# A change to a kernel

A Trainium2 kernel in raw Bass. Each change is traced through the code before it is run; then its result is given, and at the end why.

## The inputs

From the reference program:

~~~python
D_MODEL = 1024
BATCH = 1
SEQ = 512
DEPTH = 2
CTX_LEN = 256
GRID_W = 64
N_MIXERS = 2
N_CONV_LAYERS = (DEPTH + 1) // 2
N_RET_LAYERS = DEPTH // 2
CONV_WIDTH = 31
RET_HEADS = 4
RET_DK = D_MODEL // RET_HEADS
RET_DV = D_MODEL // RET_HEADS
RET_QK = RET_HEADS * RET_DK
RET_V = RET_HEADS * RET_DV
RET_IN = 2 * RET_QK + 3 * RET_V
RET_CHUNK = 128
FFN_DIM = ((8 * D_MODEL // 3 + 127) // 128) * 128
FFN_CONV_WIDTH = 3
ROPE_BASE = 10000.0
NORM_EPS = 1e-6
GN_EPS = 1e-5
kernel_name = "hybrid_conformer_retention_dit"
_drawn_inputs = setup_inputs
def setup_inputs(seed: int = 0) -> dict:
    key = jax.random.key(seed)
    ks = jax.random.split(key, 32)
    f32 = jnp.float32
    d, f = D_MODEL, FFN_DIM
    na, nb = N_CONV_LAYERS, N_RET_LAYERS
    def nrm(k, shape, scale):
        return jax.random.normal(k, shape, f32) * scale
    base_decay = jnp.asarray(np.log(-np.log(1.0 - 2.0 ** (-5.0 - np.arange(RET_HEADS)))), dtype=f32)
    return {
        "x": nrm(ks[0], (BATCH, SEQ, d), 1.0),
        "c": nrm(ks[1], (BATCH, d), 1.0),
        "ctx": nrm(ks[2], (BATCH, CTX_LEN, d), 1.0),
        "c_ctx": nrm(ks[3], (d,), 1.0),
        "ada_w": nrm(ks[4], (DEPTH, d, 6 * d), 0.5 * d ** -0.5),
        "ada_b": nrm(ks[5], (DEPTH, 6 * d), 0.01),
        "norm1_g": 1.0 + nrm(ks[6], (DEPTH, d), 0.02),
        "norm2_g": 1.0 + nrm(ks[7], (DEPTH, d), 0.02),
        "conv_pw1_w": nrm(ks[8], (na, d, 2 * d), d ** -0.5),
        "conv_pw1_b": nrm(ks[9], (na, 2 * d), 0.01),
        "conv_dw_w": nrm(ks[10], (na, CONV_WIDTH, d), CONV_WIDTH ** -0.5),
        "conv_dw_b": nrm(ks[11], (na, d), 0.01),
        "conv_ln_g": 1.0 + nrm(ks[12], (na, d), 0.02),
        "conv_ln_b": nrm(ks[13], (na, d), 0.01),
        "conv_pw2_w": nrm(ks[14], (na, d, d), d ** -0.5),
        "conv_pw2_b": nrm(ks[15], (na, d), 0.01),
        "ret_w_in": nrm(ks[16], (nb, d, RET_IN), d ** -0.5),
        "ret_w_out": nrm(ks[17], (nb, RET_V, d), RET_V ** -0.5),
        "ret_decay_f": base_decay[None, :] + nrm(ks[18], (nb, RET_HEADS), 0.01),
        "ret_decay_b": base_decay[None, :] + nrm(ks[19], (nb, RET_HEADS), 0.01),
        "ret_gn_f": 1.0 + nrm(ks[20], (nb, RET_V), 0.02),
        "ret_gn_b": 1.0 + nrm(ks[21], (nb, RET_V), 0.02),
        "ffn_w_in": nrm(ks[22], (DEPTH, d, 2 * f), d ** -0.5),
        "ffn_dw_w": nrm(ks[23], (DEPTH, FFN_CONV_WIDTH, f), FFN_CONV_WIDTH ** -0.5),
        "ffn_dw_b": nrm(ks[24], (DEPTH, f), 0.01),
        "ffn_w_out": nrm(ks[25], (DEPTH, f, d), f ** -0.5),
        "final_g": 1.0 + nrm(ks[26], (d,), 0.02),
    }
def setup_inputs(seed=0):
    import zlib
    import numpy as np
    out = dict(_drawn_inputs(seed))
    spreads = {}
    factors = {'ada_b': 2.978,
     'norm1_g': 5.068,
     'norm2_g': 6.264,
     'conv_pw1_b': 8.0,
     'conv_dw_b': 8.0,
     'conv_ln_g': 8.0,
     'conv_ln_b': 8.0,
     'conv_pw2_b': 8.0,
     'ret_gn_f': 8.0,
     'ret_gn_b': 8.0,
     'ffn_dw_b': 8.0,
     'final_g': 2.792}
    for name, (base, spread) in spreads.items():
        noise = np.random.default_rng([zlib.crc32(name.encode()), seed]).standard_normal(out[name].shape)
        drawn = base * np.exp(spread * noise) if base else spread * noise
        out[name] = __import__('jax').numpy.asarray(drawn.astype(out[name].dtype))
    for name, factor in factors.items():
        out[name] = (out[name] * factor).astype(out[name].dtype)
    return out
~~~

## The kernel

This version passes the check below. Parts that the changes do not touch are left out, as marked.

~~~python
from contextlib import ExitStack
import concourse.bass as bass
from concourse import mybir
F32 = mybir.dt.float32
F32R = mybir.dt.float32r
ALU = mybir.AluOpType
ACT = mybir.ActivationFunctionType
ds = bass.ds
P = 128
D = 1024
KT = D // P
LAT, CTX = 512, 256
TOK = LAT + CTX
LT, CT = LAT // P, CTX // P
PART = CTX
DEPTH = 2
# ... lines 17 to 32 left out
RING = 4
# ... lines 34 to 47 left out
S_XT = 0
S_PW1 = S_XT + 12
# ... lines 50 to 79 left out
DW_W = 256
FFN_DW_W = 512
GROUP = 4
FIRST_GROUPS = [0, 2, 1, 3]
# ... lines 84 to 91 left out
def backbone(nc, x, c, ctx_tok, c_ctx, ada_w, ada_b, norm1_g, norm2_g, pw1_w, pw1_b, dw_w, dw_b, ln_g, ln_b,
             pw2_w, pw2_b, ret_w_in, ret_w_out, decay_f, decay_b, gn_f, gn_b, ffn_w_in, ffn_dw_w, ffn_dw_b,
             ffn_w_out, final_g, eye, ages, tri_low, tri_up, rope_row, rope_col, token_cols, out):
    with ExitStack() as stack:
        def sb(name, shape, dt=F32, where=stack):
            return where.enter_context(nc.sbuf_tensor(name, shape, dt))
        def sem(name):
            return stack.enter_context(nc.semaphore(name))
        X = sb("X", [P, KT, TOK])
        H_hi = sb("H_hi", [P, KT, TOK], F32R)
        H_lo = sb("H_lo", [P, KT, TOK], F32R)
        w_raw = sb("w_raw", [P, RING, KT * P])
        w_hi = sb("w_hi", [P, RING, KT * P], F32R)
        w_lo = sb("w_lo", [P, RING, KT * P], F32R)
        rstd = sb("rstd", [P, TOK])
        sq = sb("sq", [P, 2, TOK])
        tmp = sb("tmp", [P, 2, TOK])
        par = sb("par", [P, 768])
        ident = sb("ident", [P, P])
        mean_of = sb("mean_of", [P, P])
        eps = sb("eps", [P, 2])
        silu_c = sb("silu_c", [P, KT, 32])
        mod = sb("mod", [P, DEPTH, 48, 2])
        gain = sb("gain", [P, DEPTH, 2, KT, 2])
# ... lines 116 to 141 left out
        with ExitStack() as ph:
            mid_hi = sb("mid_hi", [P, 8, TOK], F32R, ph)
            mid_lo = sb("mid_lo", [P, 8, TOK], F32R, ph)
            m32 = sb("m32", [P, 2, TOK], F32, ph)
# ... lines 146 to 160 left out
        flat_tmp, flat_sq = (a[:].rearrange("p a b -> p (a b)") for a in (tmp, sq))
        upad = [flat_tmp[:, 0:PADW], flat_sq[:, 0:PADW]]
# ... lines 163 to 170 left out
        def ada_row(m):
# ... lines 172 to 174 left out
            return flat_tmp[:, 2 * TOK - GROUP * P:] if beside else ada_row0[:]
        ada_tail = w_raw[:, 2:4, :].rearrange("p s n -> p (s n)").rearrange("p (k n) -> p k n", n=GROUP * P)
# ... lines 177 to 185 left out
        kctx = q_dec.rearrange("p a b -> p (a b)").rearrange("p (d t v) -> p d t v", d=2, t=CT)
        vctx = rot.rearrange("p (t v) -> p t v", t=CT)
        xin = conv[:, :, :].rearrange("p a b -> p (a b)")[:, 0:6 * D].rearrange("p (t d) -> p t d", t=6)
        prow = tmp[:, :, :].rearrange("p a b -> p (a b)")[:, 0:768].rearrange("p (a b) -> p a b", b=P)
        otok = w_raw[:]
        out_rstd = tok_rstd[:, 0:LT]
        tok_std_row = tok_st[:, 0, 0, 0:1]
        ps = stack.enter_context(nc.psum_tensor("ps", [P, 8, 512], F32))
        rstd_rows = ps[:, 4:6, :].rearrange("p a b -> p (a b)")[:, 0:TOK]
        sum_acc, even_acc = ps[:, 3, 0:HALF], ps[:, 4, 0:HALF + 1]
        raw_ready = [sem(f"raw_ready{r}") for r in range(RING)]
        hi_ready = sem("hi_ready")
        lo_ready = sem("lo_ready")
        unit_done = sem("unit_done")
        slot_read = [sem("slot_read0"), sem("slot_read1")]
        par_rows = sem("par_rows")
        tap_rows = sem("tap_rows")
        consts_in = sem("consts_in")
        eye_in = sem("eye_in")
        ages_in = sem("ages_in")
        tokens_in = [sem("tokens_in0"), sem("tokens_in1"), sem("tokens_in2")]
        ada_first_in = [sem(f"ada_first_in{g}") for g in range(4)]
# ... lines 208 to 210 left out
        filled = sem("filled")
        par_T = sem("par_T")
        par_ready = sem("par_ready")
# ... lines 214 to 225 left out
        diag_ready = sem("diag_ready")
        rows_ready = sem("rows_ready")
        xn_ready = sem("xn_ready")
# ... lines 229 to 290 left out
        LATS, CTXS = slice(0, LAT), slice(LAT, TOK)
        FIRST_CTX = [ps[:, 2, 0:CTX], ps[:, 6, 0:CTX]]
        def part(t):
            return slice(t * PART, (t + 1) * PART)
        def groups(both):
            return [(0, LATS), (1, CTXS)] if both else [(0, LATS)]
# ... lines 297 to 311 left out
        def xg(t, j):
            if t:
                return X[:, j, CTXS]
            return m32[:, j // 3, (j % 3) * PART:(j % 3 + 1) * PART] if j < 6 else sq[:, j - 6, CTXS]
# ... lines 316 to 320 left out
            return (PRODS - 2) * b + n - (1 if n < ACT_EVEN else 2)
        def xn(j, cols=slice(0, TOK)):
            return conv[:, j, cols]
        block = stack.enter_context(nc.Block())
        def load_first(eng, m, half):
            rows = slice(half * D // 2, (half + 1) * D // 2)
            g = FIRST_GROUPS[m]
            eng.dma_start(ada_first[m][half], ada_w[0][rows, g * GROUP * P:(g + 1) * GROUP * P]
                          .rearrange("(k p) n -> p k n", p=P)).then_inc(ada_first_in[m], 16)
        @block.sync
        def _(sp):
            for n, (lo, rows, src) in enumerate([
                    (C_COL, 8, c.rearrange("b (t p) -> (b t) p", p=P)),
                    (C_COL + 8, 8, c_ctx.rearrange("(t p) -> t p", p=P)),
                    (0, 96, ada_b.rearrange("l (t p) -> (l t) p", p=P)),
                    (NORM1, 16, norm1_g.rearrange("l (t p) -> (l t) p", p=P)),
                    (NORM2, 16, norm2_g.rearrange("l (t p) -> (l t) p", p=P)),
                    (PW1_B, 16, pw1_b.rearrange("l (t p) -> (l t) p", p=P)),
# ... lines 339 to 346 left out
                    (FFN_DW_W, 66, ffn_dw_w[0].rearrange("k (t p) -> (k t) p", p=P)),
                    (FFN_DW_W + 128, 66, ffn_dw_w[1].rearrange("k (t p) -> (k t) p", p=P))]):
                r0 = lo % P
                sp.dma_start(prow[r0:r0 + rows, lo // P, :], src).then_inc(par_rows if lo < DW_W else tap_rows, 16)
                if n == 0:
                    sp.dma_start(ident[:], eye).then_inc(eye_in, 16)
            for dst, src in ((rrow[:], rope_row), (rcol[:], rope_col), (tcol[:], token_cols),
                             (decay_log[:, 0:HEADS], decay_f.to_broadcast([P, HEADS])),
                             (decay_log[:, HEADS:], decay_b.to_broadcast([P, HEADS]))):
                sp.dma_start(dst, src).then_inc(consts_in, 16)
            def load(unit, r, src):
                if not (isinstance(unit, int) and unit < RING):
                    sp.wait_ge(lo_ready, unit - (RING - 1))
                k = src.shape[0] // P
                sp.dma_start(w_raw[:, r, 0:k * P].rearrange("p (k n) -> p k n", n=P),
                             src.rearrange("(k p) n -> p k n", p=P)).then_inc(raw_ready[r], 16)
            def load_pairs(first, w, half, n):
# ... lines 364 to 368 left out
                with sp.Fori(0, n // 2) as i:
                    body(i)
            def load_cols(first, w, n):
                with sp.Fori(0, n // 2) as i:
# ... lines 373 to 382 left out
            def load_conv(unit):
                if unit < 2 * KT:
                    col = unit // 2 * P + (1 - unit % 2) * D
                    load(unit, unit % RING, pw1_w[0][:, col:col + P])
                else:
                    col = (unit - 2 * KT) * P
                    load(unit, unit % RING, pw2_w[0][:, col:col + P])
            def load_group(m):
                layer, g = (m % 2, m // 2 - 2 + (4 if m % 2 == 0 else 0)) if m < 20 else (1, m - 12)
                for half in range(2):
                    sp.wait_ge(ada_done, 2 * m - 1 + half)
# ... lines 394 to 402 stand in the diff
            load_group(4)
            for b in range(KT + 2):
                load_conv(2 * b + 4)
                load_conv(2 * b + 5)
                for m in (2 * b + 5, 2 * b + 6):
                    if m < 24:
                        load_group(m)
            load_ffn(FFN0, 0)
            for h in range(HEADS):
                for part in range(5):
                    for u in range(2):
                        unit = 2 * (RET + 5 * h + part) + u
                        load(unit, unit % RING, ret_w_in[0][:, part * D + h * DH + u * P:part * D + h * DH + (u + 1) * P])
            load_cols(RET_OUT, ret_w_out[0], KT // 2)
            load_ffn(FFN1, 1)
            def store(t, c, half):
                tok = (2 * t + c) * P
                sp.dma_start(out[0][tok:tok + P, out_cols(half)], otok[:, 2 * t + c, out_cols(half)]).then_inc(stored, 16)
            for n in range(4):
                sp.wait_ge(out_by_act, n + 1)
                store(0, n % 2, n // 2)
            for half in range(2):
                sp.wait_ge(out_by_act, 4 + half + 1)
                store(1, 0, half)
                sp.wait_ge(out_by_dve, half + 1)
                store(1, 1, half)
            sp.wait_ge(stored, 16 * KT)
        @block.gpsimd
        def _(pool):
            nc.gpsimd.memset(mean_of[:], 1.0 / D).then_inc(filled, 1)
            nc.gpsimd.memset(eps[:, 0:1], NORM_EPS).then_inc(filled, 1)
# ... lines 434 to 444 stand in the diff
            def add_products(b, ns):
                p = b % 2
                for n in ns:
                    at = add_at(b, n)
                    pool.wait_ge(prod_ready, PRODS * b + n + 1)
                    if at:
# ... lines 451 to 455 left out
            def finish_rows(b):
# ... lines 457 to 465 left out
                pool.wait_ge(slot_read[1], S_PW1 // 2 + b + 1)
# ... lines 467 to 478 left out
            for j in range(KT):
                if j < KT - 1:
                    pool.wait_ge(centered, KT + j + 1)
                else:
                    pool.wait_ge(slot_read[0], S_LN // 2 + 1)
                square_centered(1, j)
            pool.wait_ge(slot_read[1], S_LN // 2 + 1)
# ... lines 486 to 502 left out
        def _(pe):
            def mm(o, a, b, first, last):
                return nc.tensor.matmul(o, a, b, start=first, stop=last, skip_group_check=True)
            def slot_free(s, half):
# ... lines 507 to 509 left out
                if not (isinstance(half, int) and half < 1):
                    pe.wait_ge(slot_read[p], half)
            def unit_product(unit, r, kt, src, streams, ready=None, done=unit_done, k0=0, k1=None, first_done=None):
                s_hi, s_lo = src
                pe.wait_ge(lo_ready, unit + 1)
                for n, (o, toks) in enumerate(streams):
                    for k in range(k0, kt if k1 is None else k1):
# ... lines 517 to 519 left out
                        for a, b in ((a_hi, s_hi), (a_hi, s_lo), (a_lo, s_hi)):
                            m = mm(o, a, b[:, k, toks], k == 0 and a is a_hi and b is s_hi, k == kt - 1 and a is a_lo)
# ... lines 522 to 528 left out
            def pair_block(blk, q, s, half, src, both, ready):
                slot_free(s, half)
                for h in range(2):
                    streams = [(slot(s % 2, h), LATS)]
                    if both:
                        streams.append((slot(s % 2, 2)[:, h * CTX:(h + 1) * CTX], CTXS))
                    unit_product(2 * blk + h, 2 * q + h, KT, src, streams, ready)
            def sum_squares(norm, t):
# ... lines 537 to 539 left out
                mm(stat_bank(norm, t), mean_of[:], rstd[:, part(t)], True, True).then_inc(sq_summed, 1)
            def sum_tiles(norm, t, squared, n_at, steps, src):
                for n in range(steps):
                    pe.wait_ge(squared, n_at + n + 1)
                    tiles = src(n)
                    for a, tile in enumerate(tiles):
                        last = n == steps - 1 and a == len(tiles) - 1
                        m = mm(stat_bank(norm, t), mean_of[:], tile, n == 0 and a == 0, last)
                    m.then_inc(sq_summed if n == steps - 1 else stat_used, 1)
            def first_two(blk, s, kt, src, both, ready):
                streams = [[(ps[:, u, :], LATS)] + ([(FIRST_CTX[u], CTXS)] if both else []) for u in range(2)]
# ... lines 551 to 565 left out
            def part_slot_free(s, n):
                if n < 2:
                    slot_free(s + n, None)
                elif n >= 6:
                    pe.wait_ge(slot_read[(s + n) % 2], (s + n) // 2 - 2)
# ... lines 571 to 581 left out
            def retention_out(blk, s, norm):
                src, early = (y_hi, y_lo), KT - 2
                streams = [[(ps[:, OUT_BANK[u], :], LATS)] for u in range(FULL)]
# ... lines 585 to 596 left out
            def out_phase_norm(blk, s, kt, src, both, ready, norm):
                first_two(blk, s, kt, src, both, ready)
                for u in range(2, FULL):
                    slot_free(s + u, None)
                    streams = [(slot((s + u) % 2, 0), LATS)] + \
                        ([(slot((s + u) % 2, 2)[:, 0:CTX], CTXS)] if both else [])
# ... lines 603 to 611 left out
            def token_sums(t, tiles):
                bank = 6 + (PARTS_BEFORE[5] + t) % 2
                for c in range(2):
                    for n, tile in enumerate(tiles):
                        m = mm(ps[:, bank, c:c + 1], tile[:, t * PART + c * P:t * PART + (c + 1) * P], mean_of[:, 0:1],
                               n == 0, n == len(tiles) - 1)
                m.then_inc(sq_summed, 1)
            def last_out_phase(blk, s, kt, src, ready):
                first_two(blk, s, kt, src, False, ready)
                for u in range(2, FULL):
                    slot_free(s + u, None)
                    unit_product(2 * blk + u, u, kt, src, [(slot((s + u) % 2, 0), LATS)], ready)
                unit, s = 2 * blk + FULL, s + FULL
                for t in range(2):
                    for i in range(4):
# ... lines 627 to 629 left out
                        elif n >= 6:
                            pe.wait_ge(slot_read[(s + n) % 2], (s + n) // 2)
                        unit_product(unit + i, i, kt, src, [(last_slot(s, n), part(t))], None, unit_done if t else part_done)
                        if n == 4:
# ... lines 634 to 636 left out
                            for k in (2, 3):
                                pe.wait_ge(slot_read[(s + k) % 2], (s + k) // 2 + 1)
# ... lines 639 to 652 left out
            def ada_products(m):
# ... lines 654 to 656 left out
                for half in range(2):
                    if first:
                        pe.wait_ge(ada_first_in[m], 32)
# ... lines 660 to 662 left out
                    for k in range(KT // 2):
                        o = mm(ps[32 * k:32 * k + 32, 6, :], silu_c[:, half * (KT // 2) + k, :], w[:, k, :],
# ... lines 665 to 685 left out
            token_transposes(1)
            def par_transposes(blocks, bank):
                for n, (j, rows) in enumerate(blocks):
                    m = nc.tensor.transpose(ps[:, bank, n * P:n * P + rows], prow[0:rows, j, :], ident[0:rows, 0:rows])
                m.then_inc(par_T, 1)
# ... lines 691 to 706 stand in the diff
                streams = [(slot(0, 1 - h), LATS), (ps[:, 2 if h else 5, 0:CTX], CTXS)]
                unit_product(h, h, KT, (H_hi, H_lo), streams, (h0_lo_ready, 0), unit_done if k1 == KT else None, k0, k1,
                             value_lat_done if h and k1 == KT else None)
            for p in range(2):
                pe.wait_ge(slot_read[p], S_PW1 // 2)
# ... lines 712 to 715 left out
            pe.wait_ge(par_ready, 2)
# ... lines 717 to 726 left out
            def pw1_body(i):
                for q in range(2):
# ... lines 729 to 731 left out
                    for h in range(2):
                        if h == 0:
                            pe.wait_ge(sig_ready, b)
                        else:
                            pe.wait_ge(slot_read[0], b + S_PW1 // 2)
                        unit_product(4 * i + (2 * q + h), 2 * q + h, KT, (H_hi, H_lo),
                                     [(slot(0, 1 - h), LATS), (ps[:, 2 if h else 5, 0:CTX], CTXS)],
# ... lines 739 to 749 left out
            for j in range(KT):
# ... lines 751 to 756 left out
                mm(slot(0, 0), mean_of[:], conv[:, j, 0:LAT], j == 0, j == KT - 1)
                m = mm(slot(0, 2)[:, 0:CTX], mean_of[:], conv[:, j, CTX_OUT:OUTW], j == 0, j == KT - 1)
# ... lines 759 to 765 left out
            for t in range(3):
                for i in range(4):
# ... lines 768 to 771 left out
                    if n == 1:
                        pe.wait_ge(slot_read[1], S_LN // 2 + 1)
# ... lines 774 to 779 left out
            def ffn(blk, s, layer, both):
# ... lines 781 to 784 left out
                for q, t in order:
                    if t == 0:
                        slot_free(s + q, None)
                    for h in range(2):
                        o = slot(q, 2)[:, h * CTX:(h + 1) * CTX] if t == 2 else slot(q, h)[:, part(t)]
# ... lines 790 to 795 left out
                for c_no, n in enumerate(CHUNKS):
# ... lines 797 to 802 left out
                    elif layer == DEPTH - 1:
# ... lines 804 to 810 left out
            def token_major(blk, streams):
                u0 = 2 * blk % RING
                pe.wait_ge(lo_ready, 2 * blk + 2)
                for o, t0 in streams:
                    for k in range(KT):
                        b_hi, b_lo = (w[:, u0:u0 + 2, k * P:(k + 1) * P] for w in (w_hi, w_lo))
                        a_hi, a_lo = (a[:, k, t0:t0 + P] for a in H2)
                        mm(o, a_hi, b_hi, k == 0, False)
                        mm(o, a_hi, b_lo, False, False)
                        m = mm(o, a_lo, b_hi, False, k == KT - 1)
# ... lines 821 to 831 left out
            def context_state(h, s):
                slot_free(s + 3, None)
                pe.wait_ge(slot_read[0], (s + 2) // 2 + 1)
                for d in range(2):
                    for f in range(2):
                        for t in range(CT):
                            m = mm(ps[:, 3 + d, f * DH:(f + 1) * DH], kctx[:, d, t, f * P:(f + 1) * P], vctx[:, t, :],
# ... lines 839 to 841 left out
            for h in range(HEADS):
                blk, s = RET + 5 * h, S_RET + HEAD_USES * h
                slot_free(s, None)
                for t in range(1 if h else 2):
                    for u in range(2):
                        toks = LATS if h else part(t)
# ... lines 848 to 858 left out
                for u in range(2):
                    unit_product(2 * blk + u, (2 * blk + u) % RING, KT, H2, [(slot(1, u), LATS)], None,
# ... lines 861 to 868 left out
                for j in range(LT):
# ... lines 870 to 874 left out
                    for f in range(2):
                        m = mm(ps[:, 6 + j % 2, :], kT[:, f, j * P:(j + 1) * P], qT[:, f, :], f == 0, f == 1)
# ... lines 877 to 879 left out
                for d in range(2):
# ... lines 881 to 886 left out
                    for i in range(LT):
                        o = ps[:, 3 + i // 2, (i % 2) * DH:(i % 2 + 1) * DH]
                        js = range(0, i + 1) if d == 0 else range(i, LT)
                        for n, j in enumerate(js):
                            at = sum((LT - a) if d == 0 else (a + 1) for a in range(j)) + (i - j if d == 0 else i)
                            mm(o, scores[:, d, at * P:(at + 1) * P], V[:, j, :], n == 0, False)
                        for f in range(2):
                            m = mm(o, (q_dec if d == 0 else kT)[:, f, i * P:(i + 1) * P], state[:, d, f, :], False, f == 1)
                    m.then_inc(score_done, 1)
            retention_out(RET_OUT, S_RET_OUT, 4)
            ffn(FFN1, S_FFN1, 1, False)
        @block.scalar
        def _(act):
            A = nc.scalar.activation
            def split_hi(unit, r):
                if isinstance(unit, int):
                    if unit >= UNITS:
                        return
                    act.wait_ge(raw_ready[r], 16 * (unit // RING + 1))
                    if unit >= RING:
                        act.wait_ge(unit_done, unit - (RING - 1))
                A(w_hi[:, r, :], w_raw[:, r, :], ACT.Copy).then_inc(hi_ready, 1)
            def split_hi_at(base, i, off):
                unit = base + off
                if isinstance(i, int):
                    return split_hi(unit + 4 * i, unit % RING)
                act.wait_ge(raw_ready[unit % RING], 16 * i + 16 * (unit // RING + 1))
                act.wait_ge(unit_done, 4 * i + (unit - (RING - 1)))
                A(w_hi[:, unit % RING, :], w_raw[:, unit % RING, :], ACT.Copy).then_inc(hi_ready, 1)
            def bank(p, b):
                return ps[:, 3 * p + b, :]
            def square(norm, u, w, t=None):
                cols = slice(0, w) if t is None else part(t)
                n = sq_count(norm, u, t)
                if u >= FULL and t is not None and u - 2 < FULL and norm != 2:
                    act.wait_ge(ssq_ready, add_count(norm, u - 2))
                elif u >= 3:
                    act.wait_ge(ssq_ready, add_count(norm, u - 2, t))
                A((rstd if u == 0 else sq[:, u % 2])[:, cols], X[:, u, cols], ACT.Square).then_inc(sq_ready, 1)
# ... lines 926 to 928 left out
            def norm_hi(norm, t, tiles):
# ... lines 930 to 937 left out
                for n, j in enumerate(tiles):
# ... lines 939 to 943 left out
                    A(b, b, ACT.Silu, scale=par[:, LN_G + j:LN_G + j + 1], bias=par[:, LN_B + j:LN_B + j + 1]) \
# ... lines 945 to 958 left out
            act.wait_ge(filled, 4)
            for s in range(S_PW1):
                t, jj = s // 4, s % 4
                if s == 8:
                    act.wait_ge(par_ready, 1)
                    for v in range(2):
                        A(silu_c[:, :, v], par[:, C_COL + 8 * v:C_COL + 8 * v + 8], ACT.Silu).then_inc(silu_c_ready, 1)
                act.wait_ge(xT_done, s + 1)
                A(X[:, 2 * jj:2 * jj + 2, part(t)], bank(s % 2, 0).rearrange("p (a n) -> p a n", a=2), ACT.Copy) \
                    .then_inc(slot_read[s % 2], 1)
# ... lines 969 to 973 left out
            def first_hi(j):
                act.wait_ge(mod_ready, 2 if j < KT // 2 else 4)
                act.wait_ge(xn_ready, j + 1)
                for m, toks in groups(True):
                    a = A(H_hi[:, j, toks], xn(j, toks), ACT.Identity, scale=gain[:, 0, 0, j, m:m + 1],
# ... lines 979 to 989 left out
            def products(b, ns):
                for n in ns:
                    odd = n >= ACT_EVEN
                    j = n - ACT_EVEN if odd else DVE_EVEN + n
                    col = DW_W + KT * (2 * j + (1 if odd else 0)) + b
                    w = par[:, col:col + 1]
# ... lines 996 to 1003 left out
                    if n == ACT_EVEN:
                        a = A(dst, frm, ACT.Identity, scale=w, bias=par[:, DW_B + b:DW_B + b + 1])
# ... lines 1006 to 1008 left out
            def gates(b):
                act.wait_ge(unit_done, 2 * b + 1)
                if b:
                    act.wait_ge(slot_read[0], S_PW1 // 2 + b)
                bias = par[:, PW1_B + KT + b:PW1_B + KT + b + 1]
                A(rstd[:, LATS], bank(0, 1), ACT.Sigmoid, bias=bias)
                A(rstd[:, CTXS], ps[:, 5, 0:CTX], ACT.Sigmoid, bias=bias).then_inc(sig_ready, 1)
# ... lines 1016 to 1018 left out
            for b in range(KT):
                act.wait_ge(slot_read[0], S_PW1 // 2 + b + 1)
# ... lines 1021 to 1043 left out
            A(rstd[:, part(2)], bank(0, 2)[:, 0:PART], ACT.Copy).then_inc(slot_read[1], 1)
# ... lines 1045 to 1049 left out
            def gated(p, both, gates, bias=None, lat=None, ctx=None):
# ... lines 1051 to 1057 left out
                a.then_inc(slot_read[p], 1)
            def gated_part(p, b, t, gates, bias=None):
                A(tmp[:, p, part(t)], bank(p, b)[:, 0:PART], ACT.Identity, scale=gates[t // 2],
                  bias=0.0 if bias is None else bias[t // 2]).then_inc(slot_read[p], 1)
# ... lines 1062 to 1130 left out
            def last_out_phase(blk, s, x_at):
# ... lines 1132 to 1142 left out
                for t in range(2):
                    for i in range(4):
                        u, e = FULL + i, FULL + 4 * t + i
                        last = t == 1 and i == 3
                        if not last:
# ... lines 1148 to 1153 left out
                            A(tmp[:, p, part(t)], last_slot(s + FULL, 4 * t + i), ACT.Identity, scale=gate[u], bias=0.0) \
                                .then_inc(slot_read[p], 1)
# ... lines 1156 to 1174 left out
            def ffn(blk, s, layer, both, x_at):
                f = 0
                for c_no, n in enumerate(CHUNKS):
                    act.wait_ge(x_updated, x_at)
                    def pairs(i):
                        for q in range(2):
# ... lines 1181 to 1194 left out
                            act.wait_ge(slot_read[q], i + (s // 2 + 1))
# ... lines 1196 to 1221 left out
            for h in range(HEADS):
# ... lines 1223 to 1242 left out
                A(vctx.rearrange("p a b -> p (a b)"), ps[:, 2, :], ACT.Copy).then_inc(slot_read[0], 1)
# ... lines 1244 to 1246 left out
                A(state[:].rearrange("p d f v -> p (d f v)"), ps[:, 3:5, :].rearrange("p a b -> p (a b)"),
                  ACT.Copy).then_inc(slot_read[1], 1)
# ... lines 1249 to 1251 left out
                for d in range(2):
# ... lines 1253 to 1255 left out
                    A(gate.rearrange("p a b -> p (a b)"), ps[:, 0:2, :].rearrange("p a b -> p (a b)"), ACT.Silu) \
                        .then_inc(slot_read[0], 1)
# ... lines 1258 to 1269 left out
        def _(dve):
# ... lines 1271 to 1291 left out
            def norm_scale(norm, t, tiles):
                for j in tiles:
# ... lines 1294 to 1298 left out
                    else:
                        layer, half, m = modulation_of(norm, t)
                        o = v.scalar_tensor_tensor(b, X[:, j, part(t)], gain[:, layer, half, j, m:m + 1], rstd[:, part(t)],
# ... lines 1302 to 1320 left out
            def ada_sum(m, layer, g):
                dve.wait_ge(ada_T, m + 1)
                v.tensor_reduce(mod[:, layer, GROUP * g:GROUP * (g + 1), :],
                                ps[:, 7, :].rearrange("p (t j c) -> p t c j", j=4, c=32)[:, :, 0:2, :],
                                mybir.AxisListType.X, ALU.add).then_inc(mod_sum, 1)
            def modulation(m, layer, t0, t1, at):
                dve.wait_ge(mod_sum, m + 1)
                v.tensor_tensor(mod[:, layer, t0:t1, :], mod[:, layer, t0:t1, :],
                                two(par[:, ADA_B + 48 * layer + t0:ADA_B + 48 * layer + t1]), ALU.add) \
# ... lines 1330 to 1332 left out
                for sub, (col, g) in enumerate(((8, NORM1), (32, NORM2))):
                    if t0 <= col < t1:
                        v.scalar_tensor_tensor(gain[:, layer, sub], mod[:, layer, col:col + KT, :], 1.0,
                                               two(par[:, g + KT * layer:g + KT * (layer + 1)]), ALU.add, ALU.mult) \
                            .then_inc(mod_ready, 1)
            def first_modulation(m, half):
                dve.wait_ge(mod_sum, m)
                js = slice(half * GROUP, (half + 1) * GROUP)
                rows = par[:, ADA_B:ADA_B + 2 * KT].rearrange("p (a j) -> p a j", a=2)[:, :, js]
                cols = mod[:, 0, 0:2 * KT, :].rearrange("p (a j) c -> p a j c", a=2)[:, :, js, :]
                v.tensor_tensor(cols, cols, rows.unsqueeze(3).to_broadcast([P, 2, GROUP, 2]), ALU.add).then_inc(mod_ready, 1)
                dve.wait_ge(mod_ready, 2 * half + 1)
                v.scalar_tensor_tensor(gain[:, 0, 0, js, :], mod[:, 0, KT + half * GROUP:KT + (half + 1) * GROUP, :], 1.0,
                                       two(par[:, NORM1 + half * GROUP:NORM1 + (half + 1) * GROUP]), ALU.add, ALU.mult) \
                    .then_inc(mod_ready, 1)
                dve.wait_ge(mod_ready, 2 * half + 2)
            def first_shifted(j):
                if j >= 4:
                    dve.wait_ge(h0_lo_ready, j - 3)
                for m, toks in groups(True):
                    o = v.tensor_scalar(norm_buf[j % 4][:, toks], xn(j, toks), gain[:, 0, 0, j, m:m + 1],
# ... lines 1354 to 1360 left out
            def first_tiles(js):
                first_shifted(js[0])
                for a, j in enumerate(js):
                    if a + 1 < len(js):
                        first_shifted(js[a + 1])
                    first_lo(j)
            for t in range(6):
                if t % 2 == 0:
                    dve.wait_ge(tokens_in[t // 2], 32)
                if t == 4:
                    dve.wait_ge(par_T, 1)
                    v.tensor_copy(par[:, 0:244], ps[:, 6, 0:244]).then_inc(par_ready, 1)
# ... lines 1373 to 1382 left out
            v.tensor_tensor(tok_mv[:, :, 1], tok_mv[:, :, 1], tok_rstd[:], ALU.add).then_inc(tok_var, 1)
            dve.wait_ge(tok_std, 1)
            v.reciprocal(tok_rstd[:], tok_rstd[:]).then_inc(tok_rstd_ready, 1)
            dve.wait_ge(tok_rstd_ready, 1)
            dve.wait_ge(eye_in, 16)
            for t in range(6):
# ... lines 1389 to 1414 stand in the diff
            first_modulation(4, 1)
            first_tiles(range(KT // 2, KT))
            split_lo(3, 3)
            dve.wait_ge(h0_lo_ready, KT)
            for b in upad:
                for lo, hi in ((0, PAD // 2), (PAD // 2 + LAT // 2, CTX_PAD // 2), (CTX_PAD // 2 + CTX // 2, PHASE + 1)):
                    o = v.memset(b.rearrange("p (f m) -> p f m", f=2)[:, :, lo:hi], 0.0)
            o.then_inc(padded, 1)
            pairs = par[:, DW_W:DW_W + 2 * ODD_TAPS * KT].rearrange("p (j f b) -> p j f b", f=2, b=KT)
            v.tensor_tensor(sum_w[:, 0:ODD_TAPS * KT].rearrange("p (j b) -> p j b", b=KT), pairs[:, :, 0, :], pairs[:, :, 1, :],
                            ALU.add).then_inc(sum_w_ready, 1)
            v.tensor_scalar(sum_w[:, ODD_TAPS * KT:], par[:, DW_B:DW_B + KT], 2.0, None, ALU.mult).then_inc(sum_w_ready, 1)
# ... lines 1427 to 1430 left out
            def sum_tap(b, j):
# ... lines 1432 to 1434 left out
                else:
                    w = par[:, DW_W + KT * 2 * j + b:DW_W + KT * 2 * j + b + 1]
# ... lines 1437 to 1443 left out
                else:
                    if b >= 2:
                        dve.wait_ge(conv_ready, b - 1)
                    v.scalar_tensor_tensor(tap_sum[:, b % 2, :], frm, w, sum_acc, ALU.mult, ALU.add)                         .then_inc(slot_read[1], 1)
                    dve.wait_ge(slot_read[1], S_PW1 // 2 + b + 1)
            def even_tap(b, j):
                frm = even_in(b, j, HALF + 1)
                w = par[:, DW_W + KT * 2 * j + b:DW_W + KT * 2 * j + b + 1]
# ... lines 1452 to 1463 left out
            def taps(b, js):
                for j in js:
# ... lines 1466 to 1468 left out
            for b in range(KT):
# ... lines 1470 to 1474 left out
                bias = par[:, PW1_B + b:PW1_B + b + 1]
                ctx_v = bank(0, 2)[:, 0:CTX]
# ... lines 1477 to 1481 left out
                v.scalar_tensor_tensor(out_phases(PAD, LAT), in_phases(bank(0, 0)), bias, in_phases(rstd[:, LATS]),
                                       ALU.add, ALU.mult)
                dve.wait_ge(unit_done, 2 * b + 2)
                v.scalar_tensor_tensor(out_phases(CTX_PAD, CTX), in_phases(ctx_v), bias, in_phases(rstd[:, CTXS]),
                                       ALU.add, ALU.mult).then_inc(slot_read[0], 1)
                dve.wait_ge(slot_read[0], S_PW1 // 2 + b + 1)
# ... lines 1488 to 1492 left out
                ada_sum(4 + 2 * b, 0, 4 + b)
# ... lines 1494 to 1497 left out
                ada_sum(5 + 2 * b, 1, b)
# ... lines 1499 to 1502 left out
            def last_rows(b):
# ... lines 1504 to 1506 left out
                for n in range(LAST_ODD):
                    j = ODD_TAPS - LAST_ODD + n
                    col = DW_W + KT * (2 * j + 1) + b
                    if n:
                        dve.wait_ge(last_row, n)
                    v.scalar_tensor_tensor(row, odd_in(b, j, HALF), par[:, col:col + 1], row, ALU.mult, ALU.add) \
# ... lines 1513 to 1524 left out
            def center(t):
                for j in range(KT):
                    last = j == KT - 1
                    mean = bank(0, 0)[:, part(t)]
                    v.tensor_tensor(conv_part(j, t), conv_part(j, t), mean, ALU.subtract) \
                        .then_inc(slot_read[0] if last and t else centered, 1)
# ... lines 1531 to 1539 left out
            dve.wait_ge(slot_read[0], S_LN // 2 + 1)
            recip(1, 1)
            def residual(s, x_at, i, u, both, col):
                w = TOK if both else LAT
                p = (s + u) % 2
                if isinstance(i, int) and i == 0:
                    dve.wait_ge(slot_read[p], (s + u) // 2 + 1)
                else:
                    dve.wait_ge(slot_read[p], 2 * i + ((s + u) // 2 + 1))
# ... lines 1549 to 1552 left out
            def residual_part(s, x_at, e, u, t):
                p = (s + e) % 2
                dve.wait_ge(slot_read[p], (s + e) // 2 + 1)
                v.tensor_tensor(X[:, u, part(t)], X[:, u, part(t)], tmp[:, p, part(t)], ALU.add).then_inc(x_updated, 1)
# ... lines 1557 to 1601 left out
            def last_out_phase(blk, s, x_at):
# ... lines 1603 to 1611 left out
                for t in range(2):
                    for i in range(4):
# ... lines 1614 to 1618 left out
                        if t and i == 3:
                            dve.wait_ge(unit_done, 2 * blk + KT)
                            v.scalar_tensor_tensor(X[:, u, part(t)], last_slot(s + FULL, 4 * t + i), mod[:, 1, 40 + u, 0:1],
                                                   X[:, u, part(t)], ALU.mult, ALU.add).then_inc(x_updated, 1)
# ... lines 1623 to 1662 left out
            def ffn(blk, s, layer, both, x_at):
# ... lines 1664 to 1666 left out
                for c_no, n in enumerate(CHUNKS):
                    def pairs(i):
                        for q in range(2):
# ... lines 1670 to 1688 left out
                            o.then_inc(slot_read[q], 1)
# ... lines 1690 to 1712 left out
            def rotate(p, dst, scale, n, frees=None):
                for f in range(2):
# ... lines 1715 to 1723 left out
                    for a in range(2):
                        to, frm = slice(64 * a, 64 * a + 64), slice(64 - 64 * a, 128 - 64 * a)
                        o = v.scalar_tensor_tensor(grid(rot, to), grid(src, frm), scale, cs[1][to], ALU.mult, ALU.mult)
                        if f == 1 and a == 1 and frees is not None:
                            o.then_inc(slot_read[p], 1)
                            dve.wait_ge(slot_read[p], frees)
# ... lines 1730 to 1738 left out
            for h in range(HEADS):
# ... lines 1740 to 1775 left out
                o.then_inc(slot_read[1], 1)
# ... lines 1777 to 1793 left out
                for d in range(2):
# ... lines 1795 to 1801 left out
                    dve.wait_ge(slot_read[0], (s + 4 + 2 * d) // 2 + 1)
# ... lines 1803 to 1823 left out
                    o.then_inc(slot_read[1], 1)
                    dve.wait_ge(slot_read[1], (s + 5 + 2 * d) // 2 + 1)
# ... lines 1826 to 1838 left out
def shape_constants():
# ... lines 1840 to 1848 left out
    col = np.stack([p, p + LAT - P, CTX - 1 - p, CTX - 1 - P - p, p, p + P], axis=1).astype(f)
# ... lines 1850 to 1872 left out
~~~

## The check

Each version is built for the chip and then run in the instruction-level simulator with its race detector on. The run must end, and the outputs must be finite and agree with the reference within bounds. A version can fail by a data race, a semaphore race, a deadlock, NaN or inf, wrong values, a read of memory that it has not written, or a refusal by the build. The simulator fills memory that was never written with NaN and refuses most reads of bytes that still belong to an earlier tile. The race detector takes semaphore waits and drains, with what follows from them, as order. Queue order serves between TensorE's matmuls and transposes, except in the row-tile case below; on another engine it does not order a compute instruction's write after an earlier compute instruction's read, whatever the distance. It also counts as data races, when nothing orders them, two engines on one PSUM bank and 32-partition quadrant, reads included; two matmuls from different row tiles of one tiling mode into one bank and quadrant; and two Pool instructions in which different Q7 cores both read or both write the same 16 partitions, the cores being counted from each operand's start partition. A wait on an engine's compute instruction covers its earlier compute instructions. Most reads of SBUF or PSUM bytes last written under another tensor's name are refused, padding included.

## Change 1, to the kernel above

~~~diff
--- before.py
+++ after.py
@@ -394,9 +394,6 @@
                     rows = slice(half * D // 2, (half + 1) * D // 2)
                     sp.dma_start(ada[:, half], ada_w[layer][rows, g * GROUP * P:(g + 1) * GROUP * P]
                                  .rearrange("(k p) n -> p k n", p=P)).then_inc(ada_in[half], 16)
-            sp.wait_ge(ada_first_in[0], 32)
-            load_conv(0)
-            load_conv(1)
             sp.wait_ge(ada_done, 6)
             load_conv(2)
             load_conv(3)
@@ -434,11 +431,17 @@
             nc.gpsimd.memset(eps[:, 1:2], GN_EPS).then_inc(filled, 1)
             nc.gpsimd.memset(silu_c[:], 0.0).then_inc(filled, 1)
             pool.wait_ge(tokens_in[0], 32)
+            def load_gate_or_value(unit):
+                col = (1 - unit) * D
+                pool.dma_start(w_raw[:, unit, :].rearrange("p (k n) -> p k n", n=P),
+                               pw1_w[0][:, col:col + P].rearrange("(k p) n -> p k n", p=P)).then_inc(raw_ready[unit], 16)
             for m in range(2):
                 for half in range(2):
                     load_first(pool, m, half)
+            load_gate_or_value(0)
             for half in range(2):
                 load_first(pool, 2, half)
+            load_gate_or_value(1)
             for half in range(2):
                 pool.wait_ge(ada_done, 1 + half)
                 load_first(pool, 3, half)
@@ -691,16 +694,16 @@
             pe.wait_ge(par_rows, 16 * 12)
             par_transposes([(0, 128), (1, 116)], 6)
             token_transposes(2)
-            pe.wait_ge(filled, 4)
-            pe.wait_ge(diag_ready, 1)
-            mm(ps[:, 4, :], mean_of[:], flat_sq[:, LATS], True, True)
-            mm(ps[:, 5, 0:CTX], mean_of[:], flat_sq[:, CTXS], True, True).then_inc(rows_ready, 1)
             pe.wait_ge(silu_c_ready, 2)
             pe.wait_ge(par_ready, 1)
             ada_products(0)
             pe.wait_ge(tap_rows, 16 * 4)
             par_transposes([(2, 128), (3, 120), (4, 66), (5, 66)], 1)
             ada_transposes(0)
+            pe.wait_ge(filled, 4)
+            pe.wait_ge(diag_ready, 1)
+            mm(ps[:, 4, :], mean_of[:], flat_sq[:, LATS], True, True)
+            mm(ps[:, 5, 0:CTX], mean_of[:], flat_sq[:, CTXS], True, True).then_inc(rows_ready, 1)
             ada_products(1)
             ada_transposes(1)
             def first_block(h, k0, k1):
@@ -1389,26 +1392,28 @@
                 o = v.tensor_scalar(flat_sq[:, t * P:(t + 1) * P], ident[:], tok_rstd[:, t:t + 1], float(D),
                                     ALU.mult, ALU.mult)
             o.then_inc(diag_ready, 1)
+            dve.wait_ge(par_T, 2)
+            v.tensor_copy(par[:, 256:504], ps[:, 1, 0:248])
+            for layer in range(DEPTH):
+                o = v.tensor_copy(par[:, FFN_DW_W + P * layer:FFN_DW_W + P * layer + 66],
+                                  ps[:, 1, 256 + P * layer:256 + P * layer + 66])
+            o.then_inc(par_ready, 1)
+            ada_sum(0, 0, FIRST_GROUPS[0])
             for p in range(2):
                 dve.wait_ge(slot_read[p], S_PW1 // 2)
             dve.wait_ge(rows_ready, 1)
-            for j in range(KT):
-                v.tensor_tensor(xn(j), X[:, j, :], rstd_rows, ALU.mult).then_inc(xn_ready, 1)
-                if j == 5:
-                    dve.wait_ge(par_T, 2)
-                    v.tensor_copy(par[:, 256:504], ps[:, 1, 0:248])
-                    for layer in range(DEPTH):
-                        o = v.tensor_copy(par[:, FFN_DW_W + P * layer:FFN_DW_W + P * layer + 66],
-                                          ps[:, 1, 256 + P * layer:256 + P * layer + 66])
-                    o.then_inc(par_ready, 1)
-            dve.wait_ge(xn_ready, KT)
+            def normed_rows(js):
+                for j in js:
+                    v.tensor_tensor(xn(j), X[:, j, :], rstd_rows, ALU.mult).then_inc(xn_ready, 1)
+                dve.wait_ge(xn_ready, js[-1] + 1)
+            normed_rows(range(KT // 2))
             dve.wait_ge(par_ready, 2)
-            ada_sum(0, 0, FIRST_GROUPS[0])
             ada_sum(1, 0, FIRST_GROUPS[1])
             first_modulation(2, 0)
             split_lo(0, 0)
             first_tiles(range(KT // 2))
             split_lo(1, 1)
+            normed_rows(range(KT // 2, KT))
             ada_sum(2, 0, FIRST_GROUPS[2])
             split_lo(2, 2)
             ada_sum(3, 0, FIRST_GROUPS[3])
~~~

### Trace

1. The hunks in order.
   - SP: drops `wait_ge(ada_first_in[0], 32)`, `load_conv(0)` and `load_conv(1)`. It touches `w_raw` slots 0 and 1 and `raw_ready[0]`, `raw_ready[1]`.
   - Pool: adds `load_gate_or_value(0)` after the loads of m = 0, 1 and `load_gate_or_value(1)` after m = 2. Same slots and semaphores.
   - PE: moves the two `mean_of` matmuls into banks 4 and 5 (`rows_ready`) behind `ada_products(0)`, the bank 1 parameter transposes and `ada_transposes(0)`.
   - DVE: puts the bank 1 copies (`par_ready`) and `ada_sum(0, ...)` before the `rows_ready` wait. It splits the eight `xn` products into j = 0..3 and j = 4..7, the second half after `first_tiles(range(KT // 2))` and `split_lo(1, 1)`.

2. Weight columns. The old `load_conv(0)` has col = 0 + 1*D = 1024, and `load_conv(1)` has col = 0. The new `col = (1 - unit) * D` gives 1024 and 0. The view is [128, 8, 128] on both sides and fp32 to fp32. It is a plain DMA, legal on the Pool queue, with increment 16. ACT's `split_hi(0, 0)` waits `raw_ready[0]` at 16*(0//4+1) = 16. Counts agree.

3. Are slots 0 and 1 free when Pool writes them? The old loads waited only for `ada_first_in[0]`, a load completion and not a release of those slots, so they had no dependence on a reader. `ada_tail` covers slots 2 and 3 only, and their loads keep `ada_done, 6`. The next write of slot 0 is unit 4 on SP. It waits `lo_ready` at 4-3 = 1, which follows the split of unit 0 and therefore the full `raw_ready[0]` count. The two DMAs on that semaphore are not in flight together, so the move to another issuing engine closes.

4. PE order against DVE order: can a cycle form? DVE needs `par_T` 2, then `ada_T` 1 for `ada_sum(0)`, then `rows_ready`. PE issues the bank 1 transposes (`par_T` 2), then `ada_transposes(0)`, then the rows. The moved waits `filled, 4` and `diag_ready, 1` are met by Pool and by DVE before its wait on `par_T` 2. `ada_transposes(1)` writes bank 7 after `ada_sum(0)` may have read it. That sum now comes earlier on DVE and does not depend on the rows. The bodies of `ada_products` and `ada_transposes` are partly left out, but none of the printed DVE work they could need now stands behind `rows_ready` that did not before. No cycle appears.

5. Banks of the moved matmuls. Token transposes are evacuated through `bank(s % 2, 0)`, banks 0 and 3. Parameters use banks 6 and 1, ada products bank 6, and `ada_sum` bank 7. Banks 4 and 5 are untouched until the row matmuls. `flat_sq` holds the six diagonal blocks until `rows_ready`, and DVE waits for that before the later first tiles. On DVE, the two bank 1 `tensor_copy` lines only need `par_T` 2, which they wait for. `ada_sum(0)` writes `mod`, and `first_modulation(2, 0)` waits `mod_sum` 2. This part closes.

6. Counts of `xn_ready`. The first call increments to 4 and waits `js[-1] + 1` = 4; the second reaches 8 and waits 8. ACT's `first_hi(j)` waits `xn_ready, j + 1`, so tile 4 waits for 5, and it waits `mod_ready` 4. DVE supplies both later without needing `first_hi(4)` first. `first_shifted` runs for j = 0..3 in the first call, each with xn written and waited for. `X[:, 4..7, :]` has no printed writer in this stretch. No fault here.

7. Who else uses banks 4 and 5 while the second half of `xn` is outstanding? `rstd_rows = ps[:, 4:6, :]...[:, 0:TOK]` covers bank 4 columns 0..511 and bank 5 columns 0..255. Each `v.tensor_tensor(xn(j), X[:, j, :], rstd_rows, ALU.mult)` reads both. On PE, `first_block` for h = 0 has `streams = [(slot(0, 1 - h), LATS), (ps[:, 2 if h else 5, 0:CTX], CTXS)]`, so its context stream writes bank 5 columns 0..255, exactly the context part of the rows.

8. What holds that write back? `unit_product(0, 0, ...)` waits `lo_ready` 1, met by `split_lo(0, 0)`. Its per-tile readiness is `(h0_lo_ready, 0)`, and for k = 0..3 that is met by `first_lo(0..3)` inside `first_tiles(range(4))`. The earlier printed waits are `slot_read[p]` at `S_PW1 // 2` = 6. In the new DVE order every one of these is satisfied before `normed_rows(range(4, 8))` is reached. In the old order all eight products and `dve.wait_ge(xn_ready, KT)` preceded `first_lo(0)`, so `h0_lo_ready` 1 implied that the rows were dead. That implication is gone.

9. Does the first half of block 0 really run then? The calls of `first_block` stand in left-out lines 712 to 726. A wait there on `xn_ready` 8, or placing block 0 behind a transpose that needs `ada_sum(2)`, would order it. The signature `first_block(h, k0, k1)` allows a partial k range, which is useful for starting on tiles 0..3 before tiles 4..7 are modulated. DVE's own order (`split_lo(0, 0)`, tiles 0..3, `split_lo(1, 1)`, then `ada_sum(2)`) matches a PE that multiplies both units over k = 0..3 before the later ada groups. The old program needed no `xn_ready` wait on PE. On the printed waits, bank 5 is unguarded.

10. Consequences. For k0 = 0 the first matmul starts the group and overwrites bank 5. DVE then reads `rstd_rows` for j = 4..7 while PE writes, or after it. The Trainium skill's PSUM page says that two engines on one bank and quadrant at once raise a collision, and that nothing arbitrates. The race detector reports unordered PE writes against DVE reads of the same bytes before any value is compared. If the timing let PE finish first, context tiles 4..7 would be scaled by partial gate sums, but the missing order is met earlier. Tile 0 of the context stream may come after the latent stream's products over k = 0..3. That delay is time and not an order.

11. Remaining banks. Block 0 writes its latents to bank 1, whose parameters are copied before `par_ready` 2; DVE waits for that before `split_lo(0, 0)`, and PE waits for `lo_ready` 1. Block h = 1 uses banks 0 and 2, which do not meet `rstd_rows`. Bank 4 has no early PE writer in the printed lines.

12. Weighing. The Pool loads, the moved row matmuls and the counts close. The fault that stands is bank 5: PE's context gate for unit 0 against DVE's late reads of `rstd_rows`, with only `h0_lo_ready` and `lo_ready` between them, both now raised before those reads. The doubt is a hidden wait in lines 712 to 726. The forecast is a data race on PSUM bank 5.

Verdict before the run: it fails with a data race (chance of passing: 24 in 100).

### Result

The version failed with a data race.

~~~text
PsumBankConflict: PSUM bank conflict (core 0): DVE READ(ps) and the earlier PE WRITE(ps) both use PSUM bank 5, partitions 0-31, and nothing orders them: the earlier instruction is PE instruction #92 and engine DVE is only synchronized with PE instructions through #80.
Prior Instruction I-1462 :  PE Matmult out=[dt.float32@ps_set+2560:[[4096, 128], [1, 256]]] in=[dt.float32r@H_hi_set+1280:[[6144, 128], [1, 256]], dt.float32r@w_lo_set+128:[[4096, 128], [1, 128]]] start_tensor_calc=False stop_tensor_calc=False tile_size=(128, 128) tile_position=(0, 0) 
Current Instruction I-11936 : DVE TensorTensor out=[dt.float32@conv_set+3136:[[6272, 128], [1, 768]]] in=[dt.float32@X_set+3072:[[6144, 128], [1, 768]], dt.float32@ps_set+2048:[[4096, 128], [1, 768]]] op=AluOpType.mult  update:S[xn_ready]++1
~~~

## Trying a fix

Steps 7 to 10 found it: `ps_set+2560` is bank 5, written by PE I-1462 (#92), and DVE I-11936 reads the rows with `X_set+3072`, j = 4. The context stream must wait for `xn_ready` at `KT`; waiting there leaves the latent products and the split of `xn` as changed.

~~~diff
--- before.py
+++ after.py
@@ -513,8 +513,11 @@
                 if not (isinstance(half, int) and half < 1):
                     pe.wait_ge(slot_read[p], half)
-            def unit_product(unit, r, kt, src, streams, ready=None, done=unit_done, k0=0, k1=None, first_done=None):
+            def unit_product(unit, r, kt, src, streams, ready=None, done=unit_done, k0=0, k1=None, first_done=None,
+                             ctx_free=None):
                 s_hi, s_lo = src
                 pe.wait_ge(lo_ready, unit + 1)
                 for n, (o, toks) in enumerate(streams):
+                    if n and ctx_free is not None:
+                        pe.wait_ge(xn_ready, ctx_free)
                     for k in range(k0, kt if k1 is None else k1):
                         if ready is not None and n == 0:
@@ -710,5 +713,5 @@
                 streams = [(slot(0, 1 - h), LATS), (ps[:, 2 if h else 5, 0:CTX], CTXS)]
                 unit_product(h, h, KT, (H_hi, H_lo), streams, (h0_lo_ready, 0), unit_done if k1 == KT else None, k0, k1,
-                             value_lat_done if h and k1 == KT else None)
+                             value_lat_done if h and k1 == KT else None, None if h else KT)
             for p in range(2):
                 pe.wait_ge(slot_read[p], S_PW1 // 2)
~~~

The wait for 8 puts every DVE read of `rstd_rows` before the first context matmul into bank 5. DVE reaches `normed_rows(range(KT // 2, KT))` after `split_lo(1, 1)`, and no printed line before it needs a product of `first_block`, so no cycle is expected. The latent stream writes bank 1 and h = 1 banks 0 and 2, none of them read as rows. The risk is a second fault that the first one hid. Chance of passing: 84 in 100.

The patched version stopped with an error in the simulator.

~~~text
RuntimeError: Attempt to update semaphore #100 raw_ready0 but it's being used by a software dma
~~~

### A second try, on top of the first

The run shows no bank 5 conflict; the first patch left a second fault of change 1, the semaphore. `load_gate_or_value(0)` increments `raw_ready[0]` from the Pool queue, which makes `raw_ready0` a semaphore of a software DMA. SP's `load_conv(4)`, through `load` with r = 0, then updates the same semaphore from its hardware queue, and the simulator refuses that. Unit 5 would meet the same refusal on `raw_ready[1]`. Step 3 compared only the counts and the flight times. A repair has to give the two Pool loads their own semaphores, keeping them on Pool. ACT waits on these for units 0 and 1. As `raw_ready[0]` and `raw_ready[1]` then miss one load each, the printed waits in `split_hi` and `split_hi_at` must ask for 16 less in slots 0 and 1.

~~~diff
--- before.py
+++ after.py
@@ -195,4 +195,5 @@
         sum_acc, even_acc = ps[:, 3, 0:HALF], ps[:, 4, 0:HALF + 1]
         raw_ready = [sem(f"raw_ready{r}") for r in range(RING)]
+        first_raw = [sem(f"first_raw{r}") for r in range(2)]
         hi_ready = sem("hi_ready")
         lo_ready = sem("lo_ready")
@@ -435,5 +436,5 @@
                 col = (1 - unit) * D
                 pool.dma_start(w_raw[:, unit, :].rearrange("p (k n) -> p k n", n=P),
-                               pw1_w[0][:, col:col + P].rearrange("(k p) n -> p k n", p=P)).then_inc(raw_ready[unit], 16)
+                               pw1_w[0][:, col:col + P].rearrange("(k p) n -> p k n", p=P)).then_inc(first_raw[unit], 16)
             for m in range(2):
                 for half in range(2):
@@ -909,5 +910,8 @@
                     if unit >= UNITS:
                         return
-                    act.wait_ge(raw_ready[r], 16 * (unit // RING + 1))
+                    if unit < 2:
+                        act.wait_ge(first_raw[unit], 16)
+                    else:
+                        act.wait_ge(raw_ready[r], 16 * (unit // RING + (0 if r < 2 else 1)))
                     if unit >= RING:
                         act.wait_ge(unit_done, unit - (RING - 1))
@@ -917,5 +921,5 @@
                 if isinstance(i, int):
                     return split_hi(unit + 4 * i, unit % RING)
-                act.wait_ge(raw_ready[unit % RING], 16 * i + 16 * (unit // RING + 1))
+                act.wait_ge(raw_ready[unit % RING], 16 * i + 16 * (unit // RING + (0 if unit % RING < 2 else 1)))
                 act.wait_ge(unit_done, 4 * i + (unit - (RING - 1)))
                 A(w_hi[:, unit % RING, :], w_raw[:, unit % RING, :], ACT.Copy).then_inc(hi_ready, 1)
~~~

Each semaphore now has one kind of DMA. Unit 4 is the first load on `raw_ready[0]` and waits for 16 * 1, unit 8 for 32; slots 2 and 3 keep their counts. The risk is a wait on `raw_ready` in a left-out line that still counts the first load, which would stall, or a loop over `split_hi_at` that begins at unit 0. All printed waits are adjusted, which makes a pass likely. Chance of passing: 82 in 100.

The patched version passed the check.

The run confirms both patches together: the check, deadlock included, passes; the patched version was not run on a chip. Together they cure both faults. `ctx_free` holds unit 0's context stream until `xn_ready` is 8. That gives up the context products' overlap with the late `xn` products but keeps that of the latent products of unit 0 that PE issues before the wait. PE takes its instructions in order, so whatever it issues after the wait is held too, latent products included. A wait before `unit_product` in `first_block` would also serve for unit 0, holding back its latents too (not run). The first patch alone ran and stopped at the second fault; the second patch was not run without the first. The second try says that step 3 compared only the counts and the flight times; the counts are in step 2, and step 3 also checked that the slots were free.

## Why change 1 failed

The rule that decides the first fault, one engine at a time per PSUM bank and quadrant, stands in the check and on the Trainium skill's PSUM page. Before the change, all eight products and `dve.wait_ge(xn_ready, KT)` came before any `first_lo`. By that page a chip would be harmed on overlap: status 1004 and wrong reads. PE may also have overwritten the rows by then (not run).

The second fault has its own rule, which the simulator's refusal shows: a semaphore in use by a software DMA is refused another kind of update. The message does not name the updater; that it is one of SP's loads, unit 4's being the first on that semaphore, is inferred from the printed loads, and the pass with separate semaphores agrees with it. Before the change SP issued every printed load on `raw_ready`, so the two kinds never met there. With separate semaphores for the Pool loads, the waits for later units in those slots must leave out the load that moved.

The trace in hindsight. Steps 7 and 8 decided the first fault and hold. Step 9 rested on left-out lines, guessing that PE runs unit 0 over k = 0..3 early. The message settles the part that matters: no hidden wait orders that context product behind the late read. The closing of step 3 does not hold: the slots were free, but moving the loads to another issuing engine did not close, since `raw_ready[0]` and `raw_ready[1]` then took loads from each kind of queue. Step 12 repeats that closing for the Pool loads and fails with it. Step 4's closing on deadlock is borne out by the pass of the patched version, which adds one wait on PE.

To carry over. When part of a loop of reads from PSUM is moved behind the step that releases the next matmuls, list every bank and quadrant those matmuls write and check that the delayed reads use none of them or are waited for. When a DMA moves to the Pool queue, check which queues issue the other DMAs on its semaphore, and if it gets its own, recount every wait on the old one.
